# A change to a kernel

A Trainium2 kernel in raw Bass. Each change is traced through the code before it is run; then its result is given, and at the end why.

## The inputs

From the reference program:

~~~python
D_MODEL = 1024
BATCH = 1
SEQ = 512
DEPTH = 1
CHUNK = 64
MEM_LEN = 256
MIX_DIM = D_MODEL
GLA_HEADS = 4
GLA_DV = MIX_DIM // 2 // GLA_HEADS
GLA_DK = GLA_DV // 2
GLA_GATE_RANK = 16
GLA_TAU = 16.0
SB_HEADS = 8
SB_HD = MIX_DIM // 2 // SB_HEADS
SB_BLOCK = 128
MEM_HEADS = 4
MEM_HD = D_MODEL // MEM_HEADS
N_EXPERTS = 32
TOP_K = 4
D_EXPERT = D_MODEL
SWIGLU_LIMIT = 7.0
SWIGLU_ALPHA = 1.702
EXPERT_BLOCK = 128
EPS = 1e-5
Q_G = GLA_HEADS * GLA_DK
V_G = GLA_HEADS * GLA_DV
SB_W = SB_HEADS * SB_HD
IN_SPLITS = (Q_G, Q_G, V_G, GLA_GATE_RANK, V_G, SB_W, SB_W, SB_W)
IN_DIM = sum(IN_SPLITS)
IN_OFFSETS = tuple(int(v) for v in np.cumsum(IN_SPLITS)[:-1])
kernel_name = "hybrid_gla_stickbreak_moe_block"
_drawn_inputs = setup_inputs
def setup_inputs(seed: int = 0) -> dict:
    key = jax.random.key(seed)
    ks = jax.random.split(key, 24)
    def nrm(k, shape, scale):
        return jax.random.normal(k, shape, jnp.float32) * scale
    def gain(k, shape):
        return 1.0 + 0.05 * jax.random.normal(k, shape, jnp.float32)
    L = DEPTH
    return {
        'x': nrm(ks[0], (BATCH, SEQ, D_MODEL), 1.0),
        'mem': nrm(ks[1], (BATCH, MEM_LEN, D_MODEL), 1.0),
        'g_mix': gain(ks[2], (L, D_MODEL)),
        'w_in': nrm(ks[3], (L, D_MODEL, IN_DIM), D_MODEL ** -0.5),
        'w_gla_gate': nrm(ks[4], (L, GLA_GATE_RANK, Q_G), GLA_GATE_RANK ** -0.5),
        'b_gla_gate': nrm(ks[5], (L, Q_G), 0.5),
        'g_gla_head': gain(ks[6], (L, GLA_DV)),
        'w_out': nrm(ks[7], (L, MIX_DIM, D_MODEL), MIX_DIM ** -0.5),
        'g_mem_q': gain(ks[8], (L, D_MODEL)),
        'g_mem_kv': gain(ks[9], (L, D_MODEL)),
        'w_mq': nrm(ks[10], (L, D_MODEL, MEM_HEADS * MEM_HD), D_MODEL ** -0.5),
        'w_mk': nrm(ks[11], (L, D_MODEL, MEM_HEADS * MEM_HD), D_MODEL ** -0.5),
        'w_mv': nrm(ks[12], (L, D_MODEL, MEM_HEADS * MEM_HD), D_MODEL ** -0.5),
        'w_mo': nrm(ks[13], (L, MEM_HEADS * MEM_HD, D_MODEL), (MEM_HEADS * MEM_HD) ** -0.5),
        'g_ffn': gain(ks[14], (L, D_MODEL)),
        'w_router': nrm(ks[15], (L, D_MODEL, N_EXPERTS), D_MODEL ** -0.5),
        'b_router': nrm(ks[16], (L, N_EXPERTS), 0.01),
        'w_gu': nrm(ks[17], (L, N_EXPERTS, D_MODEL, 2 * D_EXPERT), D_MODEL ** -0.5),
        'b_gu': nrm(ks[18], (L, N_EXPERTS, 2 * D_EXPERT), 0.02),
        'w_down': nrm(ks[19], (L, N_EXPERTS, D_EXPERT, D_MODEL), D_EXPERT ** -0.5),
        'b_down': nrm(ks[20], (L, N_EXPERTS, D_MODEL), 0.02),
        'g_final': gain(ks[21], (D_MODEL,)),
    }
def setup_inputs(seed=0):
    import zlib
    import numpy as np
    out = dict(_drawn_inputs(seed))
    spreads = {}
    factors = {'b_gu': 5.846, 'b_down': 6.682}
    for name, (base, spread) in spreads.items():
        noise = np.random.default_rng([zlib.crc32(name.encode()), seed]).standard_normal(out[name].shape)
        drawn = base * np.exp(spread * noise) if base else spread * noise
        out[name] = __import__('jax').numpy.asarray(drawn.astype(out[name].dtype))
    for name, factor in factors.items():
        out[name] = (out[name] * factor).astype(out[name].dtype)
    return out
~~~

## The kernel

This version passes the check below. Parts that the changes do not touch are left out, as marked.

~~~python
from contextlib import ExitStack
import numpy as np
import concourse.bass as bass
from concourse import mybir
F32 = mybir.dt.float32
F32R = mybir.dt.float32r
I32 = mybir.dt.int32
U32 = mybir.dt.uint32
ALU = mybir.AluOpType
ACT = mybir.ActivationFunctionType
AX = mybir.AxisListType
P = 128
T = 512
TT = T // P
D = 1024
KT = D // P
# ... lines 17 to 24 left out
E = 32
K = 4
C = 96
# ... lines 28 to 36 left out
        self.names, self.bank, self.taker, self.before = [], {}, {}, {}
        self.last, self.next = {}, 0
# ... lines 39 to 41 left out
        self.before[name] = self.last.get(b)
        self.last[b] = name
        self.names.append(name)
        self.bank[name], self.taker[name] = b, taker
# ... lines 46 to 93 left out
        for half in range(2):
# ... lines 95 to 123 left out
def build(nc, x, mem, g_mix, w_in, w_gla_gate, b_gla_gate, g_gla_head, w_out, g_mem_q, g_mem_kv,
# ... lines 125 to 128 left out
    with ExitStack() as ctx:
        def sb(name, shape, dt=F32):
            return ctx.enter_context(nc.sbuf_tensor(name, shape, dt))
        def sem(name):
            return ctx.enter_context(nc.semaphore(name))
        ring = sb("ring", [P, 6, 4096])
# ... lines 135 to 140 left out
        H = sb("H", [P, KT, T])
        mix_at = nc.sbuf_base
        MIX = sb("MIX", [P, KT, T])
# ... lines 144 to 148 left out
        STb = sb("STb", [P, 2048])
# ... lines 150 to 155 left out
        ident = sb("ident", [P, P])
# ... lines 157 to 160 left out
        before = sb("before", [P, P])
# ... lines 162 to 188 left out
        state = STb[:, :].rearrange("p (c j d) -> p c j d", c=N_CHUNKS, j=2)
        gla_junk = MIX[:, 0, 0:P]
        mem_rows = VSb[:, :].rearrange("p (i d) -> p i d", i=MT_)
        mem_junk = STb[:, 0:D]
        kmT = RGb[:, :].rearrange("p (k m) -> p k m", k=KT)
        vm = STb[:, :].rearrange("p (i d) -> p i d", i=MT_)
# ... lines 195 to 212 left out
        count = QGb[:, 936:968]
# ... lines 214 to 218 left out
        pick_rhs = STb[:, 0:16 * 3 * E].rearrange("p (n c) -> p n c", n=16)
        onehot = pick_rhs[:, :, 0:E]
        in_slot = [a[:, 384 * b:384 * b + 384].rearrange("p (n c) -> p n c", n=K)
# ... lines 222 to 229 stand in the diff
        over_e = QGb[:, 0:32]
        over_before = QGb[:, 32:64]
        over_upto = QGb[:, 64:96]
# ... lines 233 to 251 left out
        gate_last = KDb[0:C, 290:291]
# ... lines 253 to 256 left out
        x_rows = H[0:C, 0:2, :].rearrange("p a b -> p (a b)")
        y_rows = H[0:C, 2:4, :].rearrange("p a b -> p (a b)")
        g_fin = H[:, 4:6, :].rearrange("p a b -> p (a b)")
# ... lines 260 to 263 left out
        lin_h = fl[:, 768:1536].rearrange("p (k c) -> p k c", k=KT)
        xs_next = fl[:, 1536:2304].rearrange("p (k c) -> p k c", k=KT)
        xsT = fl[:, 2304:3072].rearrange("p (k c) -> p k c", k=KT)
# ... lines 267 to 273 stand in the diff
        sb_lo = [scratch_r[:, 2560 * b + SB_COLS:2560 * b + 2 * SB_COLS] for b in range(2)]
        neg_tri_r = nc.alloc_sbuf_tensor_at("neg_tri_r", [P, P], F32R, offset=tri_at)
        neg_ones_r = nc.alloc_sbuf_tensor_at("neg_ones_r", [P, P], F32R, offset=tri_at + P * 4)
        H_hi = nc.alloc_sbuf_tensor_at("H_hi", [P, KT, T], F32R, offset=h_at)
        H_lo = nc.alloc_sbuf_tensor_at("H_lo", [P, KT, T], F32R, offset=x_at)
        w_glr_lo = nc.alloc_sbuf_tensor_at("w_glr_lo", [P, KT, 16], F32R, offset=glr_at)
        MIX_lo = nc.alloc_sbuf_tensor_at("MIX_lo", [P, KT, T], F32R, offset=mix_at)
# ... lines 281 to 284 left out
        act_hi = nc.alloc_sbuf_tensor_at("act_hi", [P, KT, C], F32R, offset=v_at)
        act_lo = nc.alloc_sbuf_tensor_at("act_lo", [P, KT, C], F32R, offset=v_at + 768 * 4)
        xs_hi = nc.alloc_sbuf_tensor_at("xs_hi", [P, KT, C], F32R, offset=v_at + 1536 * 4)
        xs_lo = nc.alloc_sbuf_tensor_at("xs_lo", [P, KT, C], F32R, offset=v_at + 2304 * 4)
        psum = ctx.enter_context(nc.psum_tensor("psum", [P, 8, 512], F32))
        def bank(name):
            return psum[:, plan.bank[name], :]
# ... lines 292 to 301 left out
        s_bd = sem("b_down_loaded")
# ... lines 303 to 354 left out
        s_xrow = sem("item_rows_gathered")
        s_xt = sem("item_rows_transposed")
        s_m = [sem(f"item_chunk_loaded_{j}") for j in range(12)]
# ... lines 358 to 362 left out
        s_dlo = sem("down_chunk_lo_ready")
        s_dused = sem("down_chunk_multiplied")
# ... lines 365 to 373 left out
        s_xnext = sem("next_xT_ready")
        s_xhi = sem("xT_hi_ready")
        s_xlo = sem("xT_lo_ready")
        s_xs = sem("xT_in_place")
        s_gcur = sem("item_gate_column_ready")
        s_yrow = sem("item_y_rows_ready")
        s_sidx = sem("scatter_index_ready")
        s_scat = sem("item_rows_added")
        s_yfree = sem("item_y_rows_scattered")
# ... lines 383 to 388 stand in the diff
        s_fout = sem("final_rows_ready")
        s_out = sem("output_stored")
        class Chain:
# ... lines 392 to 401 left out
        def wait_filled(eng, name):
            eng.wait_ge(s_full, plan.filled(name))
        def wait_emptied(eng, name):
            eng.wait_ge(s_act_took if plan.taker[name] == "act" else s_dve_took, plan.emptied(name))
        def cols(w, a, n=512):
            return w[0, :, a:a + n].rearrange("(k p) c -> p k c", p=P)
        def slot(s):
            return ring[:, s, :].rearrange("p (k c) -> p k c", k=KT)
# ... lines 410 to 420 left out
        SLOT_FREED = {0: ("y2", 3, 1), 1: ("y2", 3, 1), 2: ("y2", 3, 0), 3: ("y2", 3, 0),
# ... lines 422 to 450 left out
        def lin_w(c):
            return ring_half(ring, 8 + c)
        def lin_lo(c):
            return ring_half(ring_r, 8 + c)
        def gate_w(c):
            return ring_half(ring, 4 + c)
        def down_w(c):
            return ring_half(ring, c)
        def down_lo(c):
            return ring_half(ring_r, c)
        def chunk_hi(c):
            return w_hi[c // 2][:, c % 2, :, :]
# ... lines 463 to 468 left out
        def _(sp):
            for i in range(TT):
                sp.dma_start(X[:, i, :], x[0, i * P:(i + 1) * P, :]).then_inc(s_x[i], 16)
            for n, (s, src, after) in enumerate(LOADS):
# ... lines 473 to 478 left out
                if n == 0:
# ... lines 480 to 484 left out
                    continue
# ... lines 486 to 490 left out
            def load_lin(e, c):
                sp.dma_start(lin_w(c), gu_rows(e, c, D)).then_inc(s_m[8 + c], 16)
            def load_gate(e, c):
                sp.dma_start(gate_w(c), gu_rows(e, c, 0)).then_inc(s_m[4 + c], 16)
            def load_down(e, c):
                sp.dma_start(down_w(c), down_rows(e, c)).then_inc(s_m[c], 16)
            for c in range(4):
                wait_filled(sp, SLOT_FREED[4 + c // 2])
                load_lin(0, c)
            for c in range(4):
                wait_filled(sp, SLOT_FREED[2 + c // 2])
                load_gate(0, c)
# ... lines 503 to 522 stand in the diff
            n = sp.value_load(n_items_i[0:1, 0:1], min_val=E, max_val=MAX_ITEMS)
            m = sp.value_load(last_item_i[0:1, 0:1], min_val=E - 1, max_val=MAX_ITEMS - 1)
            with sp.Fori(2, n) as t:
# ... lines 526 to 530 left out
                for c in range(4):
# ... lines 532 to 534 left out
                    sp.wait_ge(s_dused, 4 * t - 3 + c)
                    load_down(d, c)
            d = sp.value_load(item_expert[0:1, bass.ds(m, 1)], min_val=0, max_val=E - 1)
            for c in range(4):
                sp.wait_ge(s_lused, 4 * m + c + 1)
# ... lines 540 to 547 stand in the diff
            for i in range(TT):
                sp.wait_ge(s_fout, i + 1)
                sp.dma_start(out[0, i * P:(i + 1) * P, :], xn[:, i, :]).then_inc(s_out, 16)
            sp.wait_ge(s_out, 16 * TT)
        @block.tensor
        def _(pe):
            mm = nc.tensor.matmul
# ... lines 555 to 559 left out
            def done(last):
                last.then_inc(s_full, 1)
            def contract_split(dst, lhs, rhs, order=range(KT), before_k=lambda n, k: None, last=True):
                for n, k in enumerate(order):
                    before_k(n, k)
                    for j, (a, b) in enumerate(((0, 0), (0, 1), (1, 0))):
                        ins = mm(dst, lhsT=lhs(a, k), rhs=rhs(b, k), start=n == 0 and j == 0,
# ... lines 567 to 574 left out
            done(nc.tensor.transpose(b[:, 0:4 * KT], gain_rows, ident[0:4 * KT, 0:4 * KT]))
            def transpose_rows(stage, src, count, tiles_first):
                def transpose(k, i):
                    return nc.tensor.transpose(bank((stage, k))[:, i * P:(i + 1) * P],
                                               src[:, i, k * P:(k + 1) * P], ident[:, :])
                for i in range(TT - 1 if tiles_first else 0):
                    pe.wait_ge(s_xn, count + i + 1)
# ... lines 582 to 585 left out
                for k in range(KT):
                    if not tiles_first:
                        begin((stage, k))
                    for i in range(TT - 1 if tiles_first else 0, TT):
                        if k == 0:
                            pe.wait_ge(s_xn, count + i + 1)
                        last = transpose(k, i)
                    done(last)
# ... lines 594 to 600 left out
            for u in range(2):
                pe.wait_ge(s_chi, split_count("q", u))
                pe.wait_ge(s_clo, split_count("q", u))
                for j in range(4):
                    b = begin(("qs", j)) if u == 0 else bank(("qs", j))
                    for k in range(4 * u, 4 * u + 4):
                        if j == 0:
                            wait_emptied(pe, ("hT", k))
                        for n, (lo_w, lo_x) in enumerate(((0, 0), (0, 1), (1, 0))):
                            last = mm(b, lhsT=chunk_part("q", lo_w)[:, k, j * P:(j + 1) * P],
                                      rhs=all_rows(lo_x, k), start=k == 0 and n == 0, stop=k == KT - 1 and n == 2,
                                      skip_group_check=True)
                    if u == 1:
                        done(last)
            for j in range(4):
                wait_split("k")
                b = begin(("ks", j))
                done(contract_split(b, chunk_cols("k", j * P, P), all_rows))
            pe.wait_ge(s_bgu, 16)
            b = begin(("bgu",))
            for f in range(16):
                last = nc.tensor.transpose(b[:, f * E:(f + 1) * E], bgu_rows[:, f * P:(f + 1) * P],
                                           ident[0:32, 0:32])
            done(last)
            for i in range(TT):
                wait_split("v")
                b = begin(("vs", i))
                done(contract_split(b, rows(i), chunk_cols("v", 0, 512)))
# ... lines 629 to 700 left out
            def sb_scores(p):
                for i in range(TT):
                    for u in range(2):
                        r = 64 * u
                        last = mm(sb_seg(u, i), lhsT=ksT[r:r + 64, p, i * P:(i + 1) * P],
                                  rhs=qsT[r:r + 64, p, i * P:T], start=SB_SEG[i][1] == 0, stop=True,
                                  skip_group_check=True)
                last.then_inc(s_sbz, 1)
            def sb_suffix(h):
                pe.wait_ge(s_sblo, h + 1)
                for part in (sb_hi[h % 2], sb_lo[h % 2]):
                    for i in range(TT):
                        for i2 in range(i, TT):
                            o = SB_SEG[i2][2]
                            last = mm(sb_seg(h, i, i2 - i), lhsT=(neg_tri_r if i2 == i else neg_ones_r)[:, :],
                                      rhs=part[:, o:o + T - i2 * P], start=False, stop=True,
                                      skip_group_check=True)
                last.then_inc(s_sbsuf, 1)
            def sb_out(p):
                b = begin(("av", p))
                pe.wait_ge(s_sbam, 2 * p + 2)
                for i in range(TT):
                    o = SB_SEG[i][2]
                    for u in range(2):
                        r, c = 64 * u, (2 * p + u) * 64
                        last = mm(b[r:r + 64, i * P:T], lhsT=vs[:, i, c:c + 64],
                                  rhs=sb_w[u][:, o:o + T - i * P], start=i == 0, stop=i == TT - 1,
                                  skip_group_check=True)
# ... lines 729 to 745 left out
            def out_part(i, f, first, last):
                for j, (a, b) in enumerate(((0, 0), (0, 1), (1, 0))):
                    ins = mm(bank(("y1", i, 0)), lhsT=(MIX_lo if a else H_hi)[:, f, i * P:(i + 1) * P],
                             rhs=chunk_part("out0", b)[:, f, :], start=first and j == 0, stop=last and j == 2,
                             skip_group_check=True)
# ... lines 751 to 816 left out
            for i in range(TT):
                for hp in range(2):
                    b = begin(("sc", i, hp))
                    for u in range(2):
                        h = 2 * hp + u
                        for dt in range(2):
                            last = mm(b[:, u * 256:(u + 1) * 256], lhsT=qmT[:, 2 * h + dt, i * P:(i + 1) * P],
                                      rhs=kmT[:, 2 * h + dt, :], start=dt == 0, stop=dt == 1)
                    done(last)
            pe.wait_ge(s_prob, TT)
            for h in range(MEM_HEADS):
                for mt in range(MT_):
                    b = begin(("pT", h, mt))
                    for i in range(TT):
                        last = nc.tensor.transpose(b[:, i * P:(i + 1) * P],
                                                   probs[:, i, h, mt * P:(mt + 1) * P], ident[:, :])
                    done(last)
            for name in (("vm", 1, 0), ("vm", 1, 1)):
                wait_emptied(pe, name)
            for h in range(MEM_HEADS):
                for mt in range(MT_):
                    wait_emptied(pe, ("pT", h, mt))
                for dt in range(2):
                    b = begin(("oc", h, dt))
                    for mt in range(MT_):
                        o = h * 256 + dt * P
                        last = mm(b, lhsT=vm[:, mt, o:o + P], rhs=probsT[:, h, mt, :],
                                  start=mt == 0, stop=mt == 1)
                    done(last)
            def route_transpose(i):
                pe.wait_ge(s_res, TT + i + 1)
                for u in range(2):
                    b = begin(("h3", i, u))
                    for k in range(4):
                        last = nc.tensor.transpose(b[:, k * P:(k + 1) * P],
                                                   X[:, i, (4 * u + k) * P:(4 * u + k + 1) * P], ident[:, :])
                    done(last)
            def route_logits(i):
# ... lines 855 to 857 left out
                for u in range(2):
                    wait_emptied(pe, ("h3", i, u))
                    for k in range(4 * u, 4 * u + 4):
                        last = mm(b[:, 0:E], lhsT=h3T[i % 2][:, k, :], rhs=w_rt[:, k, :], start=k == 0,
                                  stop=k == KT - 1)
                done(last)
            def route_ranks(i):
                b = begin(("rk", i))
                if i > 0:
                    pe.wait_ge(s_upto, i)
                    mm(b[:, 0:E], lhsT=ones[:, :], rhs=picks_upto[:, i - 1, :], start=True, stop=False)
                pe.wait_ge(s_picks, i + 1)
                done(mm(b[:, 0:E], lhsT=before[:, :], rhs=picks[:, i, :], start=i == 0, stop=True))
            def route_table(i):
                b = begin(("table",)) if i == 0 else bank(("table",))
                pe.wait_ge(s_onehot, i + 1)
                for k in range(K):
                    last = mm(b[0:C, 0:2 * E], lhsT=in_slot[i][:, k, :], rhs=pick_rhs[:, K * i + k, 0:2 * E],
                              start=i == 0 and k == 0, stop=i == TT - 1 and k == K - 1)
                if i == TT - 1:
                    done(last)
            def route_gates():
                b = begin(("tgate",))
                for i in range(TT):
                    pe.wait_ge(s_gatee, i + 1)
                    for k in range(K):
                        last = mm(b[0:C, 0:E], lhsT=in_slot[i][:, k, :], rhs=pick_rhs[:, K * i + k, 2 * E:3 * E],
                                  start=i == 0 and k == 0, stop=i == TT - 1 and k == K - 1)
                done(last)
# ... lines 887 to 905 left out
                route(step)
            b = begin(("count",))
            pe.wait_ge(s_upto, TT)
# ... lines 909 to 915 stand in the diff
            def item_transpose(t, to=T0):
                pe.wait_ge(s_xrow, 16 * t + 16)
                for k in range(KT):
                    last = nc.tensor.transpose(psum[:, to + k // 4, (k % 4) * C:(k % 4 + 1) * C],
                                               x_rows[:, k * P:(k + 1) * P], ident[0:C, 0:C])
                last.then_inc(s_xt, 1)
            def lin_transpose(t):
                pe.wait_ge(s_linrow, t + 1)
                pe.wait_ge(s_xnext, t + 1)
                for f in range(KT):
                    last = nc.tensor.transpose(psum[:, T0 + f // 4, (f % 4) * C:(f % 4 + 1) * C],
                                               lin_rows[:, f * P:(f + 1) * P], ident[0:C, 0:C])
                last.then_inc(s_lt, 1)
            def gate_block(dst, k, f, q):
                return mm(psum[:, dst, q * C:(q + 1) * C], lhsT=gate_w(k // 2)[:, k % 2, f * P:(f + 1) * P],
                          rhs=xsT[:, k, :], start=k == 0 and q == 0, stop=k == KT - 1,
# ... lines 932 to 937 stand in the diff
                    pe.wait_ge(s_gmin, 2 * t - 1)
                for c in range(4):
                    pe.wait_ge(s_llo, 4 * t + c + 1)
                    for pos in range(12):
                        k2, n, half = pos // 6, pos // 2 % 3, pos % 2
                        k = 2 * c + k2
                        a, b = TERMS[n]
                        rows_ = (xs_lo if a else xs_hi)[:, k, :]
                        cols_ = (lin_lo(c) if b else chunk_hi(c))[:, k2, half * 512:half * 512 + 512]
                        x_last = mm(psum[0:C, L0 + half, :], lhsT=rows_, rhs=cols_, start=k == 0 and n == 0,
                                    stop=k == KT - 1 and n == 2, skip_group_check=True)
                        if pos == 0:
# ... lines 950 to 960 stand in the diff
                        g1_last.then_inc(s_gused, 1)
                    if c == 2 and first:
                        wait_emptied(pe, ("gatesT",))
                        item_transpose(1, Y0)
                w_last.then_inc(s_g0, 1)
            def down_chunk(v, c, gate, lo=down_lo, to=Y0):
                pe.wait_ge(s_dlo, 4 * v + c + 1)
                if c % 2 == 0:
                    pe.wait_ge(s_actlo, 2 * v + c // 2 + 1)
                for pos in range(12):
                    k2, n, half = pos // 6, pos // 2 % 3, pos % 2
                    f = 2 * c + k2
                    a, b = TERMS[n]
                    rows_ = (act_lo if a else act_hi)[:, f, :]
                    cols_ = (lo(c) if b else chunk_hi(c))[:, k2, half * 512:half * 512 + 512]
                    x_last = mm(psum[0:C, to + half, :], lhsT=rows_, rhs=cols_, start=f == 0 and n == 0,
                                stop=f == KT - 1 and n == 2, skip_group_check=True)
                    if gate and pos < 8:
                        w_last = gate_block(G1, 2 * c + pos // 4, 4 + pos % 4, pos % 4)
                        if pos == 7:
                            w_last.then_inc(s_gused, 1)
                x_last.then_inc(s_dused, 1)
# ... lines 983 to 991 left out
            pe.sem_inc(s_dused, 4)
# ... lines 993 to 995 left out
            pe.wait_ge(s_xnext, 2)
            pe.wait_ge(s_over, 1)
            for n in range(16):
                last = mm(psum[0:C, Y0, 0:3 * MORE], lhsT=over_slot[:, n, :], rhs=over_rhs[:, n, :],
# ... lines 1000 to 1004 left out
            m = pe.value_load(last_item_i[0:1, 0:1], min_val=E - 1, max_val=MAX_ITEMS - 1)
            pe.wait_ge(s_overdone, 1)
            with pe.Fori(1, m) as t:
# ... lines 1008 to 1033 stand in the diff
            go = nc.scalar.activation
            nc.scalar.preload_act_table_set("natural_log_exp_and_others")
            for n, g in enumerate((g_mix, g_mem_q, g_mem_kv, g_ffn)):
                act.dma_start(gain_rows[n * KT:(n + 1) * KT, :],
                              g[0, :].rearrange("(k p) -> k p", p=P)).then_inc(s_gain, 16)
            def took(name, ins):
                assert plan.taker[name] == "act"
                ch_took[0] += 1
                assert plan.emptied(name) == ch_took[0], name
                ins.then_inc(s_act_took, 1)
            ch_took = [0]
            def power_half(dst, src, n):
                ch.link(go(dst, src, ACT.Ln, bias=eps_col[:, :], scale=1.0 / n))
                return go(dst, dst, ACT.Exp, scale=-0.5)
            def norm_rows(base, col):
                for i in range(TT):
# ... lines 1050 to 1052 left out
                    go(xn[:, i, :], X[:, i, :], ACT.Copy,
                       scale=rstd[:, col + i:col + i + 1]).then_inc(s_xn, 1)
# ... lines 1055 to 1059 left out
            def scaled_by_gain(name, dst, gain, k):
                wait_filled(act, name)
                took(name, go(dst, bank(name), ACT.Copy, scale=gcols[:, gain * KT + k:gain * KT + k + 1]))
            def split_hi(name, u):
# ... lines 1064 to 1067 left out
                go(chunk_part(name, 0)[:, 4 * u:4 * u + 4, :], slot(s)[:, 4 * u:4 * u + 4, :],
                   ACT.Copy).then_inc(s_chi, 1)
# ... lines 1070 to 1073 left out
            for k in range(KT):
# ... lines 1075 to 1077 left out
                go(H_hi[:, k, :], bank(("hT", k)), ACT.Copy, scale=gcols[:, k:k + 1]).then_inc(s_ahi, 1)
            split_chunk_hi("k")
            act.wait_ge(s_small, 48)
            go(w_glr_hi[:, :, :], w_glr[:, :, :], ACT.Copy).then_inc(s_ahi, 1)
            for j in (1, 3):
                wait_filled(act, ("qs", j))
                took(("qs", j), go(qsT[:, j, :], bank(("qs", j)), ACT.Copy, scale=0.125))
            split_chunk_hi("v")
            for j in (1, 3):
                wait_filled(act, ("ks", j))
                took(("ks", j), go(ksT[:, j, :], bank(("ks", j)), ACT.Copy))
            wait_filled(act, ("bgu",))
            took(("bgu",), go(bguT[:, :, :].rearrange("p f e -> p (f e)"), bank(("bgu",)), ACT.Copy))
            for i in (1, 3):
# ... lines 1092 to 1094 left out
                took(("vs", i), go(vs[:, i, :], bank(("vs", i)), ACT.Copy))
            def gate_log():
                wait_emptied(act, ("gz", 1))
                ch.link(go(KDb[:, :], log_a.rearrange("p i c -> p (i c)"), ACT.Abs))
                ch.link(go(KDb[:, :], KDb[:, :], ACT.Exp, scale=-1.0))
                go(KDb[:, :], KDb[:, :], ACT.Ln, bias=one_col[:, :]).then_inc(s_gzln, 1)
            def fill(g):
# ... lines 1102 to 1104 left out
                if kind == "qg":
                    took(g, go(qg[:, g[1], :], b, ACT.Copy, scale=0.125))
                elif kind == "vg":
                    took(g, go(vg[:, g[1], :], b, ACT.Copy))
# ... lines 1109 to 1112 left out
            def rg_exp(i):
# ... lines 1114 to 1118 left out
                go(silu_t[i % 2], rg[:, i, :], ACT.Exp, scale=-1.0).then_inc(s_rgexp, 1)
            def og_rstd(tp):
# ... lines 1121 to 1130 left out
                go(rstd[:, cs], rstd[:, cs], ACT.Exp, scale=-0.5).then_inc(s_ogr, 1)
            def gT_hi(f):
                wait_filled(act, ("gT", f))
                go(H_hi[:, f, :], bank(("gT", f)), ACT.Copy, scale=gcols[:, 4 * KT:4 * KT + 1]).then_inc(s_ahi, 1)
# ... lines 1135 to 1143 left out
            def sb_split_hi(h):
                act.wait_ge(s_sbspm, h + 1)
                go(sb_hi[h % 2], sb_sp[h % 2], ACT.Copy).then_inc(s_sbhi, 1)
# ... lines 1147 to 1153 left out
            def mix_hi(f):
                wait_filled(act, ("rg", 3))
                wait_emptied(act, ("av", f - 4))
                go(H_hi[:, f, :], MIX[:, f, :], ACT.Copy).then_inc(s_ahi, 1)
# ... lines 1158 to 1210 left out
            for k in range(KT):
                wait_filled(act, ("mT", k // 2))
                go(mT_hi[:, k, :], bank(("mT", k // 2))[:, (k % 2) * 256:(k % 2) * 256 + 256], ACT.Copy,
                   scale=gcols[:, 2 * KT + k:2 * KT + k + 1]).then_inc(s_ahi, 1)
# ... lines 1215 to 1253 left out
            for h in range(MEM_HEADS):
                for dt in range(2):
                    wait_filled(act, ("oc", h, dt))
                    go(H_hi[:, 2 * h + dt, :], bank(("oc", h, dt)), ACT.Copy).then_inc(s_ahi, 1)
# ... lines 1258 to 1261 left out
            def rows_3(i):
                act.wait_ge(s_r3, i + 1)
                go(xn[:, i, :], X[:, i, :], ACT.Copy, scale=rstd[:, 8 + i:9 + i]).then_inc(s_xn, 1)
            def h3_out(i, u=1):
# ... lines 1266 to 1268 left out
                took(("h3", i, u), go(h3T[i % 2][:, 4 * u:4 * u + 4, :].rearrange("p k t -> p (k t)"),
                                      bank(("h3", i, u)), ACT.Copy))
# ... lines 1271 to 1293 left out
            for c in range(4):
                act.wait_ge(s_m[8 + c], 16)
                if c == 2:
                    act.wait_ge(s_accinit, 16 * TT)
                go(chunk_hi(c), lin_w(c), ACT.Copy).then_inc(s_lhi, 1)
            def lin_hi(t, c):
                act.wait_ge(s_m[8 + c], 16 * t + 16)
# ... lines 1301 to 1303 left out
                else:
                    act.wait_ge(s_dused, 4 * t + c - 3)
                go(chunk_hi(c), lin_w(c), ACT.Copy).then_inc(s_lhi, 1)
            def down_hi(v, c, last=False):
                if last:
                    act.wait_ge(s_m[8 + c], 16 * v + 16)
                    act.wait_ge(s_dused, 4 * v + c - 3)
                    go(chunk_hi(c), lin_w(c), ACT.Copy).then_inc(s_dhi, 1)
                else:
                    act.wait_ge(s_m[c], 16 * v)
                    act.wait_ge(s_lused, 4 * v + c + 1)
                    go(chunk_hi(c), down_w(c), ACT.Copy).then_inc(s_dhi, 1)
            def lin_out(t):
# ... lines 1317 to 1319 left out
                go(lin_rows.rearrange("p (a b) -> p a b", a=2), psum[0:C, 2:4, :], ACT.Copy)\
                    .then_inc(s_linrow, 1)
            def sigmoid(t, half):
                act.wait_ge(s_gmin, 2 * t + half + 1)
                go(sig_h, gate_h, ACT.Sigmoid, scale=ALPHA).then_inc(s_sig, 1)
            def xT_hi(t):
                act.wait_ge(s_xnext, t + 1)
                if not isinstance(t, int) or t > 0:
                    act.wait_ge(s_lused, 4 * t)
                go(xs_hi[:, :, :], xs_next, ACT.Copy).then_inc(s_xhi, 1)
            def a_hi(t, half):
                act.wait_ge(s_actf, 2 * t + half + 1)
                act.wait_ge(s_dused, 4 * t + 2 * half + 2)
                go(act_hi[:, 4 * half:4 * half + 4, :], gate_h, ACT.Copy).then_inc(s_acthi, 1)
            def y_out(v):
                go(gate_cur, slot_gate[:, bass.ds(v - 1, 1)], ACT.Copy).then_inc(s_gcur, 1)
                act.wait_ge(s_gcur, v)
                act.wait_ge(s_dused, 4 * v + 4)
                act.wait_ge(s_yfree, v)
                go(y_rows.rearrange("p (a b) -> p a b", a=2), psum[0:C, 6:8, :], ACT.Copy,
                   scale=gate_cur).then_inc(s_yrow, 1)
# ... lines 1341 to 1349 stand in the diff
            act.dma_start(g_fin, g_final.rearrange("(a d) -> a d", a=1).broadcast_to([P, D]))\
                .then_inc(s_gfin, 16)
            lin_hi(1, 0)
# ... lines 1353 to 1400 left out
        def _(dve):
# ... lines 1402 to 1404 left out
            def took(name, ins):
                assert plan.taker[name] == "dve"
                n_took[0] += 1
                assert plan.emptied(name) == n_took[0], name
                ins.then_inc(s_dve_took, 1)
            def copy_out(name, dst, scale=None):
                wait_filled(dve, name)
                if scale is None:
                    took(name, v.tensor_copy(dst, bank(name)))
                else:
                    took(name, v.tensor_scalar(dst, bank(name), scale, None, ALU.mult))
# ... lines 1416 to 1733 left out
            def sum_gates(i):
                tile = slice(K * i, K * i + K)
                ch.wait()
                v.reduce_sum(gate_e[:, i, :], pick_rhs[:, tile, 2 * E:3 * E].rearrange("p k e -> p e k"), AX.X)\
# ... lines 1738 to 1770 left out
            def rows_out(b, at, num):
# ... lines 1772 to 1775 left out
                ch.link(v.tensor_scalar_min(src_f[:, dst], acc_f[:, dst], float(T - 1)))
# ... lines 1777 to 1787 left out
            wait_filled(dve, ("count",))
            took(("count",), v.tensor_copy(count, bank(("count",))[:, 0:E]))
            def gates_out():
# ... lines 1791 to 1797 stand in the diff
                for j in range(2, OVER):
                    ch.link(v.scalar_tensor_tensor(over_e, count, float(C * j), over_e, ALU.is_gt, ALU.add))
                ch.link(v.scalar_tensor_tensor(sums[0][:, 16:48], count, float(C * OVER), over_e, ALU.is_gt, ALU.add))
# ... lines 1801 to 1844 left out
            def overflow_out():
                dve.wait_ge(s_overt, 1)
                b = psum[:, 6, :]
# ... lines 1848 to 1863 left out
            def lin_lo_part(t, c):
                dve.wait_ge(s_lhi, 4 * t + c + 1)
                v.tensor_tensor(lin_lo(c), lin_w(c), chunk_hi(c).bitcast(F32), ALU.subtract)\
                    .then_inc(s_llo, 1)
            def last_down_lo_part(w, c):
                dve.wait_ge(s_dhi, 4 * w + c + 1)
                v.tensor_tensor(lin_lo(c), lin_w(c), chunk_hi(c).bitcast(F32), ALU.subtract)\
                    .then_inc(s_dlo, 1)
            def down_lo_part(w, c):
                dve.wait_ge(s_dhi, 4 * w + c + 1)
                v.tensor_tensor(down_lo(c), down_w(c), chunk_hi(c).bitcast(F32), ALU.subtract)\
                    .then_inc(s_dlo, 1)
            def t_bank(u, at=4):
                return psum[:, at + u, 0:4 * C].rearrange("p (k c) -> p k c", k=4)
            def over_c(a):
                return a.unsqueeze(2).broadcast_to([P, 4, C])
            def xT_next(t, at=4):
                dve.wait_ge(s_xt, t + 1)
                if not isinstance(t, int) or t > 0:
                    dve.wait_ge(s_xhi, t)
                    dve.wait_ge(s_xs, t)
# ... lines 1885 to 1887 left out
                ins.then_inc(s_xnext, 1)
            def xT_lo(t):
                dve.wait_ge(s_xhi, t + 1)
                v.tensor_tensor(xs_lo[:, :, :], xs_next, xs_hi[:, :, :].bitcast(F32), ALU.subtract)\
                    .then_inc(s_xlo, 1)
# ... lines 1893 to 1898 stand in the diff
                    dve.wait_ge(s_gmin, 2 * t)
                e = t if isinstance(t, int) else dve.value_load(item_expert[0:1, bass.ds(t, 1)], min_val=0,
                                                                max_val=E - 1)
                st.link(v.tensor_copy(bias_cur, bguT[:, :, bass.ds(e, 1)].rearrange("p f o -> p (f o)")))
            def gate_in(st, t, half):
# ... lines 1904 to 1908 left out
                st.link(v.tensor_tensor(gate_h, psum[:, half, 0:4 * C].rearrange("p (k c) -> p k c", k=4),
# ... lines 1910 to 1926 left out
            def a_lo(t, half):
                dve.wait_ge(s_acthi, 2 * t + half + 3)
                hs = slice(4 * half, 4 * half + 4)
                v.tensor_tensor(act_lo[:, hs, :], gate_h, act_hi[:, hs, :].bitcast(F32), ALU.subtract)\
                    .then_inc(s_actlo, 1)
            dve.sem_inc(s_dlo, 4)
# ... lines 1933 to 1941 stand in the diff
            overflow_rows()
            xT_next(1, 6)
# ... lines 1944 to 1956 stand in the diff
            gate_in(st, 0, 1)
            lin_lo_part(1, 3)
            activate(st, 0, 1)
# ... lines 1960 to 1963 left out
            with dve.Fori(1, m) as t:
# ... lines 1965 to 1972 left out
                lin_lo_part(t + 1, 0)
                xT_lo(t + 1)
                a_lo(t, 0)
                xT_place(t + 1)
                lin_lo_part(t + 1, 1)
                lin_lo_part(t + 1, 2)
                gate_in(st, t, 1)
                lin_lo_part(t + 1, 3)
# ... lines 1981 to 2002 left out
            v.tensor_scalar(last_oh, iota_tok, last_row, None, ALU.is_equal).then_inc(s_lasth, 1)
            for i in range(TT):
                dve.wait_ge(s_lastp, i + 1)
                dve.wait_ge(s_x[i], 48)
                v.tensor_tensor(x_fin[:, i, :].rearrange("p (a b) -> p a b", a=2),
                                x_fin[:, i, :].rearrange("p (a b) -> p a b", a=2),
                                psum[:, (4, 0, 6, 2)[i]:(4, 0, 6, 2)[i] + 2, :], ALU.add).then_inc(s_xfin, 1)
# ... lines 2010 to 2015 left out
        def _(pool):
# ... lines 2017 to 2020 left out
            for tile, value in ((ident, 1.0), (neg_tri, -1.0), (chunk_after, 1.0 / TAU), (before, 1.0)):
# ... lines 2022 to 2031 left out
            keep(ident[:, :], ALU.is_equal, 1, -1)
# ... lines 2033 to 2069 left out
            def first_gather(t):
                if t > 0:
                    pool.wait_ge(s_xt, t)
                g.indirect_dma_start(out=x_rows, out_offset=None, in_=rows_dram[:, :],
                                     in_offset=bass.IndirectOffsetOnAxis(src_row[:, t:t + 1], 0))\
                    .then_inc(s_xrow, 16)
            def gather(t):
# ... lines 2077 to 2080 left out
                g.indirect_dma_start(out=x_rows, out_offset=None, in_=rows_dram[:, :],
                                     in_offset=bass.IndirectOffsetOnAxis(gather_idx, 0))\
                    .then_inc(s_xrow, 16)
# ... lines 2084 to 2086 left out
            def scatter(w):
# ... lines 2088 to 2093 left out
                pool.wait_ge(s_yrow, w)
# ... lines 2095 to 2104 left out
            g.iota(iota_tok, pattern=[[1, T]], base=0, channel_multiplier=0, **imp).then_inc(s_toki, 1)
# ... lines 2106 to 2129 left out
~~~

## The check

Each version is built for the chip and then run in the instruction-level simulator with its race detector on. The run must end, and the outputs must be finite and agree with the reference within bounds. A version can fail by a data race, a semaphore race, a deadlock, NaN or inf, wrong values, a read of memory that it has not written, or a refusal by the build. The simulator fills memory that was never written with NaN and refuses most reads of bytes that still belong to an earlier tile.

## Change 1, to the kernel above

~~~diff
--- before.py
+++ after.py
@@ -222,8 +222,8 @@
                    for a in (VSb, RGb) for b in range(2)]
         oh_rank = VSb[:, 768:896].rearrange("p (n e) -> p n e", n=K)
         gate_e = VSb[:, 896:1024].rearrange("p (i e) -> p i e", i=TT)
-        gate_eT = STb[:, 1536:1664]
-        bdown = ring[:, 3, 0:1024]
+        gates_T = STb[C:P, 1536:2048]
+        bias_rows = H[C:P, 6:8, :].rearrange("p a b -> p (a b)")
         MORE = MAX_ITEMS - E
         sums = [QGb[:, 320 + 48 * b:368 + 48 * b] for b in range(2)]
         over_m = VSb[:, 0:1024].rearrange("p (a b) -> p a b", a=E)
@@ -267,7 +267,9 @@
         x_fin = ring[:, 2, :].rearrange("p (i d) -> p i d", i=TT)
         lin_rows = H[0:C, 6:8, :].rearrange("p a b -> p (a b)")
         iota_tok = STb[0:C, 0:T]
-        last_oh = STb[0:C, T:2 * T]
+        last_oh = STb[0:C, 1536:2048]
+        spread = STb[:, 1536:2048]
+        spread_rows = H[:, 6:8, :].rearrange("p a b -> p (a b)")
         ring_r = nc.alloc_sbuf_tensor_at("ring_split", [P, 6, 4096], F32R, offset=ring_at)
         scratch_r = ring_r[:, 4:6, :].rearrange("p a b -> p (a b)")
         sb_hi = [scratch_r[:, 2560 * b:2560 * b + SB_COLS] for b in range(2)]
@@ -383,6 +385,7 @@
         s_mstep = sem("item_dve_step")
         s_toki = sem("token_numbers_built")
         s_lasth = sem("last_item_onehot_ready")
+        s_lastd = sem("last_item_column_half_summed")
         s_lastp = sem("last_item_rows_spread")
         s_xfin = sem("last_item_rows_added")
         s_fss = sem("final_square_sum_ready")
@@ -503,20 +506,19 @@
             for i in range(TT):
                 sp.wait_ge(s_res, TT + i + 1)
                 sp.dma_start(acc_dram[i * P:(i + 1) * P, :], X[:, i, :]).then_inc(s_accinit, 16)
-                if i == TT - 1:
-                    for c in range(2):
-                        wait_filled(sp, SLOT_FREED[c // 2])
-                        load_down(0, c)
                 sp.wait_ge(s_xn, 2 * TT + i + 1)
                 sp.dma_start(rows_dram[i * P:(i + 1) * P, :], xn[:, i, :]).then_inc(s_rowsout, 16)
+            for c in range(2):
+                wait_filled(sp, SLOT_FREED[c // 2])
+                load_down(0, c)
+            sp.wait_ge(s_xrow, 16)
             wait_filled(sp, SLOT_FREED[1])
-            load_down(0, 2)
-            sp.wait_ge(s_xrow, 16)
-            load_down(0, 3)
+            for c in range(2, 4):
+                load_down(0, c)
+            sp.dma_start(bias_rows, b_down[0]).then_inc(s_bd, 16)
             for c in range(4):
                 sp.wait_ge(s_lused, c + 1)
                 load_lin(1, c)
-            for c in range(4):
                 sp.wait_ge(s_gused, c + 1)
                 load_gate(1, c)
             sp.wait_ge(s_items, 1)
@@ -540,8 +542,6 @@
                 sp.dma_start(lin_w(c), down_rows(d, c)).then_inc(s_m[8 + c], 16)
             sp.wait_ge(s_items, 1)
             sp.wait_ge(s_gused, 4 * m + 4)
-            for q in range(TT):
-                sp.dma_start(bdown[q * E:(q + 1) * E, :], b_down[0]).then_inc(s_bd, 16)
             sp.wait_ge(s_scat, 16 * m)
             for i in range(TT):
                 sp.dma_start(x_fin[:, i, :], acc_dram[i * P:(i + 1) * P, :]).then_inc(s_x[i], 16)
@@ -909,7 +909,9 @@
             done(mm(b[:, 0:E], lhsT=ones[:, :], rhs=picks_upto[:, TT - 1, :], start=True, stop=True))
             route_gates()
             b = begin(("gatesT",))
-            done(nc.tensor.transpose(b[:, 0:P], gate_e.rearrange("p i e -> p (i e)"), ident[:, :]))
+            for i in range(TT):
+                last = mm(b[C:P, i * P:(i + 1) * P], lhsT=gate_e[:, i, :], rhs=ident[:, :], start=True, stop=True)
+            done(last)
             G0, G1, L0, T0, Y0 = 0, 1, 2, 4, 6
             LAST_BANKS = (4, 0, 6, 2)
             TERMS = ((0, 0), (0, 1), (1, 0))
@@ -932,6 +934,13 @@
                           skip_group_check=True)
             def lin_and_gate(t):
                 first = isinstance(t, int) and t == 0
+                if first:
+                    pe.wait_ge(s_xs, 1)
+                    pe.wait_ge(s_m[4], 16)
+                    wait_emptied(pe, ("count",))
+                    for pos in range(8):
+                        gate_block(G0, pos // 4, pos % 4, pos % 4)
+                        g1_last = gate_block(G1, pos // 4, 4 + pos % 4, pos % 4)
                 pe.wait_ge(s_xlo, t + 1)
                 if not isinstance(t, int) or t > 0:
                     pe.wait_ge(s_linrow, t)
@@ -950,11 +959,11 @@
                             if c == 0:
                                 pe.wait_ge(s_xs, t + 1)
                             pe.wait_ge(s_m[4 + c], 16 * t + 16)
+                        if first and c == 0:
+                            continue
                         if pos < 8:
                             w_last = gate_block(G0, 2 * c + pos // 4, pos % 4, pos % 4)
                         if first and pos > 3:
-                            if c == 0 and pos == 4:
-                                wait_emptied(pe, ("count",))
                             g1_last = gate_block(G1, 2 * c + pos // 4 - 1, 4 + pos % 4, pos % 4)
                     x_last.then_inc(s_lused, 1)
                     if first:
@@ -1008,26 +1017,30 @@
                 down_and_gate(t)
                 lin_and_gate(t + 1)
             down_and_gate(m, transpose_next=False)
-            for c in range(4):
+            for c in range(3):
                 down_chunk(m + 1, c, False, lin_lo, L0)
-            def bias_rows(i):
-                for half in range(2):
-                    mm(psum[:, LAST_BANKS[i] + half, :], lhsT=gate_eT[i * E:(i + 1) * E, :],
-                       rhs=bdown[i * E:(i + 1) * E, half * 512:(half + 1) * 512], start=True, stop=False)
-            pe.wait_ge(s_bd, 64)
+            pe.wait_ge(s_dlo, 4 * m + 8)
+            for half in range(2):
+                for f in (6, 7):
+                    for n, (a, b) in enumerate(TERMS):
+                        last = mm(psum[0:C, L0 + half, :], lhsT=(act_lo if a else act_hi)[:, f, :],
+                                  rhs=(lin_lo(3) if b else chunk_hi(3))[:, f - 6, half * 512:half * 512 + 512],
+                                  start=False, stop=f == KT - 1 and n == 2, skip_group_check=True)
+                last.then_inc(s_lastd, 1)
+            def spread_half(i, half):
+                return mm(psum[:, LAST_BANKS[i] + half, :], lhsT=spread[:, i * P:(i + 1) * P],
+                          rhs=spread_rows[:, half * 512:half * 512 + 512], start=True, stop=True)
+            pe.wait_ge(s_bd, 16)
             pe.wait_ge(s_gmin, 2 * m + 2)
-            pe.wait_ge(s_yrow, m)
-            for i in range(TT - 1):
-                bias_rows(i)
             pe.wait_ge(s_lasth, 1)
             pe.wait_ge(s_yrow, m + 1)
+            for i in range(2):
+                spread_half(i, 0)
+            pe.wait_ge(s_yrow, m + 2)
             for i in range(TT):
-                if i == TT - 1:
-                    bias_rows(i)
-                for half in range(2):
-                    last = mm(psum[:, LAST_BANKS[i] + half, :], lhsT=last_oh[:, i * P:(i + 1) * P],
-                              rhs=lin_rows[:, half * 512:half * 512 + 512], start=False, stop=True)
-                last.then_inc(s_lastp, 1)
+                if i > 1:
+                    spread_half(i, 0)
+                spread_half(i, 1).then_inc(s_lastp, 1)
         @block.scalar
         def _(act):
             ch = Chain(act, s_act)
@@ -1341,9 +1354,10 @@
             def y_out_last(v):
                 go(gate_last, slot_gate[:, bass.ds(v - 1, 1)], ACT.Copy).then_inc(s_gcur, 1)
                 act.wait_ge(s_gcur, v)
-                act.wait_ge(s_dused, 4 * v + 4)
-                go(lin_rows.rearrange("p (a b) -> p a b", a=2), psum[0:C, 2:4, :], ACT.Copy,
-                   scale=gate_last).then_inc(s_yrow, 1)
+                for half in range(2):
+                    act.wait_ge(s_lastd, half + 1)
+                    go(lin_rows[:, half * 512:half * 512 + 512], psum[0:C, 2 + half, :], ACT.Copy,
+                       scale=gate_last).then_inc(s_yrow, 1)
             act.sem_inc(s_dhi, 4)
             act.sem_inc(s_acthi, 2)
             xT_hi(0)
@@ -1791,7 +1805,7 @@
                 wait_filled(dve, ("tgate",))
                 took(("tgate",), v.tensor_copy(slot_gate[:, dst], bank(("tgate",))[0:C, 0:E]))
                 wait_filled(dve, ("gatesT",))
-                took(("gatesT",), v.tensor_copy(gate_eT, bank(("gatesT",))[:, 0:128]))
+                took(("gatesT",), v.tensor_copy(gates_T, bank(("gatesT",))[C:P, :]))
             def overflow():
                 ch.link(v.memset(QGb[:, 320:416], 0.0))
                 ch.link(v.tensor_single_scalar(over_e, count, float(C), ALU.is_gt))
@@ -1893,6 +1907,8 @@
             def xT_place(t):
                 if not isinstance(t, int) or t > 0:
                     dve.wait_ge(s_gused, 4 * t)
+                else:
+                    dve.wait_ge(s_xnext, 1)
                 v.tensor_copy(xsT, xs_next).then_inc(s_xs, 1)
             def bias(st, t):
                 if not isinstance(t, int):
@@ -1933,9 +1949,9 @@
             dve.sem_inc(s_actlo, 2)
             lin_lo_part(0, 0)
             xT_next(0)
+            xT_place(0)
+            xT_lo(0)
             gates_out()
-            xT_lo(0)
-            xT_place(0)
             for c in range(1, 4):
                 lin_lo_part(0, c)
             overflow()
@@ -1944,13 +1960,13 @@
             lin_lo_part(1, 0)
             st = Steps(0)
             bias(st, 0)
+            lin_lo_part(1, 1)
             xT_place(1)
             xT_lo(1)
             gate_in(st, 0, 0)
             overflow_out()
             lin_in(st, 0)
             activate(st, 0, 0)
-            lin_lo_part(1, 1)
             a_lo(0, 0)
             lin_lo_part(1, 2)
             m = dve.value_load(last_item_i[0:1, 0:1], min_val=E - 1, max_val=MAX_ITEMS - 1)
~~~

### Trace

1. Inventory of the diff.
- Views: `gates_T` is STb rows 96-127, columns 1536-2047. `bias_rows` is H rows 96-127, blocks 6-7. `last_oh` moves to STb rows 0-95, columns 1536-2047. `spread` and `spread_rows` cover all 128 rows of both. `bdown` and `gate_eT` go.
- Semaphore `s_lastd` is new.
- SP: `load_down(0, 0..1)` after the row stores, chunks 2-3 after `s_xrow` 16, one b_down DMA (`s_bd` 16), `load_lin(1,c)` and `load_gate(1,c)` interleaved. The four late b_down DMAs go.
- PE: `gatesT` by four matmuls into PSUM rows 96-127; eight G0/G1 block pairs ahead of the `s_xlo` wait; last chunk by halves; the final spread as one matmul per half.
- ACT: `y_out_last` in two halves. DVE: copy to `gates_T`, `xT_place(0)` and `xT_lo(0)` before `gates_out()`, a self wait in `xT_place`, `lin_lo_part(1, 1)` earlier.

2. `gatesT` arithmetic. `lhsT=gate_e[:, i, :]` is [128, 32] and `rhs=ident` is [128,128], so the output is [32,128] in `b[C:P, i*P:(i+1)*P]`, rows 96-127. The Trainium skill's TensorE page allows output start partitions 0/32/64/96. Each of four matmuls has start=True in one bank and quadrant. The PSUM page says this clears bits, not data; nothing accumulates afterwards, so all four column ranges hold. Result: row e, column i*128+t is gate_e[t,i,e]. The DVE copy is 32 rows by 512, from PSUM row 96 to SBUF row 96, F32. Legal, shapes agree.

3. Is `spread` complete? out[token,d] = sum of rows 0-95 (`last_oh` x `lin_rows`) plus rows 96-127 (gates x b_down). Rows 96-127 of `spread` come from `gates_out`, which takes `gatesT`; PE waits on that in `wait_emptied(pe, ("gatesT",))` at c == 2 of item 0. Rows 0-95 come under `s_lasth`. `spread_rows` rows 96-127 come from one DMA: `pe.wait_ge(s_bd, 16)`, one increment of 16. Rows 0-95 come from ACT under `s_yrow`. Nothing is read unwritten.

4. Is H[96:128, 6:8] free when the b_down DMA is issued? Its earlier use is `H_hi`, read by the y2 matmuls. SP has waited on ("y2",3,1), and on `s_xrow` 16, behind which stands the routing up to the table. Later writers of blocks 6-7 are `lin_rows`, rows 0-95 only; `g_fin` is blocks 4-5 and `x_rows`, `y_rows` are 0-3. Likewise `pick_rhs` ends at column 16*96 = 1536 of STb, where `gates_T` begins. The overflow views in omitted lines cannot be seen.

5. SP order for deadlock. The gather needs `rows_dram`, stored before SP waits on `s_xrow`. Item 0's lin and gate loads are issued earlier. In the interleaved loop c=0 needs `s_lused` 1 and `s_gused` 1, c=3 needs 4 and 4; PE gives both in `lin_and_gate(0)`, which needs no load of item 1. It progresses.

6. PE prologue. Waits: `s_xs` 1, `s_m[4]` 16, `count` emptied. Pos 0-3 give k=0 and pos 4-7 give k=1, for G0 (f 0-3) and G1 (f 4-7). Start is set only at k=0, q=0 in each bank; q=1..3 find clear bits and overwrite. In the loop c=0 does `continue`, so k 0,1 are not added twice; at c=1 the old expressions give k=2,3. After c=0, `g1_last.then_inc(s_gused, 1)` attaches to the last prologue matmul, which ends after every read of gate chunk 0. The count of `s_gused` remains 4.

7. DVE order at item 0. `xT_place(0)` reads `xs_next` just written; `dve.wait_ge(s_xnext, 1)` closes the same-engine hazard that the VectorE page warns of. `xT_lo(0)` waits `s_xhi` 1, given by ACT's `xT_hi(0)` after `s_xnext` 1. `xs_lo` may lie over routing data, but `s_xt` follows `route_gates` and `gatesT` on PE, which completes matmuls in order.

8. Did `gates_out` before `xT_lo(0)` protect a bank? Formerly `s_xlo` 1 implied `tgate` and `gatesT` were emptied before banks 0-3 were written. Now it does not. `count` has an explicit wait before G0/G1. `gatesT` is awaited before `item_transpose(1, Y0)` writes 6-7, and `tgate` is taken before it on DVE. If `tgate` sits in 0, 2 or 3, the hazard is open; the bank plan is left out. The explicit waits guard `count` for G1 and `gatesT` for Y0, which suits a plan with `tgate` high, but does not prove it.

9. `lin_lo_part(1, 1)` now precedes `gate_in(st, 0, 0)`. It needs `s_lhi` 6, from ACT `lin_hi(1, 1)`, which needs `s_m[9]` 32. SP issues that after `s_lused` 2 and `s_gused` 1. If ACT places `sigmoid(0, 0)` ahead of `lin_hi(1, 1)`, ACT would wait on `s_gmin` 1 from `gate_in` and the two would lock. That ACT sequence is omitted. `lin_hi(1, 0)` is printed immediately before the gap; no cycle is shown.

10. Last down chunk. v = m+1, c = 3: the old wait was 4v+c+1 = 4m+8, and the new one is `4 * m + 8`. `s_actlo` was awaited at c=2 and covers f 4-7. Each half adds f=6,7 by three terms, start=False, stop on f=7, n=2; index f-6 gives 0,1. Sums are complete. The omitted `s_dused` increment would have made 4m+8; its printed waiter, `y_out_last`, now uses `s_lastd`. `down_hi(last)` at c=3 needs 4(m+1) = 4m+4 and still gets it.

11. Halves in ACT. At `s_lastd` 1 ACT reads bank 2 while PE writes bank 3: separate banks, no collision. ACT's [96,512] pieces go to H blocks 6 and 7. `s_yrow` now ends at m+2; scatters wait at most on m in the printed path.

12. Final banks. `s_yrow` m+1 admits `spread_half(0,0)` in bank 4 and `spread_half(1,0)` in bank 0. It reads `spread_rows` columns 0-511, ready. Bank 0 was read by gate input, closed by `s_gmin` 2m+2; bank 4 was read by DVE's lin input, before `a_lo`, whose `s_actlo` PE awaited. After m+2: banks 5, 1, then 6, 7 (y_out(m), earlier on ACT than m+1), then 2, 3 (both ACT halves done). `s_lastp` rises once per i, each on the second half; the first half was issued earlier and matmuls complete in order. DVE adds i=0 on banks 4-5 while PE writes others.

13. Moved b_down loads: ring slot 3 loses a user; `x_fin` in slot 2 retains its `s_gused` 4m+4 wait. One added semaphore is small against the 256 on the core, of which some are reserved.

14. Weighing. No printed line yields a fault. The riskiest access is the early G0/G1 write, closed for its known occupant by `wait_emptied(pe, ("count",))`; `tgate`'s bank and ACT's order of `lin_hi(1, 1)` stay unseen. The forecast is a pass, with a deadlock or bank race as the residual.

Verdict before the run: it passes the check (chance of passing: 75 in 100).

### Result

The version passed the check. It also gave the right result on a Trainium2 chip.

## Why change 1 passed

A near version failed with a data race:

~~~text
RaceCondition: Single-core race (core 0)
READ(MIX) without proper synchronization with prior op WRITE(MIX) which is DVE instruction #302, but this READ is only synchronized with DVE instructions through #299.
Prior Instruction I-5221 : DVE TensorTensor wait:S[item_rows_transposed]>=1 out=[dt.float32@MIX_set+1536:[[4096, 128], [1, 384]]] in=[dt.float32@psum_set+2048:[[4096, 128], [1, 384]], dt.float32@gcols_set+24:[[33, 128], [1, 4], [0, 96]]] op=AluOpType.mult 
Current Instruction I-5223 : DVE TensorCopy out=[dt.float32@MIX_set+2304:[[4096, 128], [1, 768]]] in=[dt.float32@MIX_set+1536:[[4096, 128], [1, 768]]]  update:S[xT_in_place]++1
~~~

From that version to this one:

~~~diff
--- before.py
+++ after.py
@@ -1908,4 +1908,6 @@
                 if not isinstance(t, int) or t > 0:
                     dve.wait_ge(s_gused, 4 * t)
+                else:
+                    dve.wait_ge(s_xnext, 1)
                 v.tensor_copy(xsT, xs_next).then_inc(s_xs, 1)
             def bias(st, t):
~~~

The weak place is the new order on DVE for item 0: `xT_next(0)`, then at once `xT_place(0)`. The first writes `xs_next`; the second runs `v.tensor_copy(xsT, xs_next)`. In the old order `xT_lo(0)` stood between them with `dve.wait_ge(s_xhi, t + 1)`. ACT raises `s_xhi` only after `act.wait_ge(s_xnext, t + 1)`, so that wait also covered the write. Moving `xT_place(0)` ahead removed the cover. The added `dve.wait_ge(s_xnext, 1)` restores it before the copy.

The near version differs by that branch alone. Its message names the pair. I-5221, DVE instruction #302, writes 384 columns at MIX_set+1536. I-5223 reads 768 columns from +1536 and writes them at +2304, with DVE ordered only through #299. Those offsets are `xs_next` and `xsT` in `fl`, and I-5223 carries the update of `xT_in_place`.

The deciding rule is in the VectorE skill page: the drain between two DVE instructions does not make a same-engine read-after-write safe. The message applies the same rule to this pair.

The other risk, G0/G1 blocks issued before `s_xlo`, is held by `pe.wait_ge(s_xs, 1)`, `pe.wait_ge(s_m[4], 16)` and `wait_emptied(pe, ("count",))`. The near version was not run on a chip.

The trace in hindsight. Step 7 decided it: it named the same-engine hazard on `xs_next` and closed it with `dve.wait_ge(s_xnext, 1)`, exactly the line whose absence fails. The weighing in step 14 nevertheless ranked the early G0/G1 write as riskiest, above the access that the near version broke.



Step 8 left the bank of `tgate` open and step 9 the ACT order around `lin_hi(1, 1)`; both rested on left-out lines. The pass settles that the checker found neither a bank race nor a deadlock there. Step 3 left nothing open, but step 4's doubt over omitted overflow views is likewise settled for the checker.

To carry over. When a DVE consumer is moved up next to its DVE producer, list the semaphore waits of every call it jumped over, and check that one covering the producer's write still stands before the read.
